# Feed-forward weight schedule: moving the seven-product unit pairs, and reordering and re-placing their four weight combinations (t1 to t4) across the Vector, Scalar and load streams

A Trainium2 kernel in raw Bass, reviewed for correctness before it was run.

## The reference

~~~python
import math
import jax, jax.numpy as jnp
from jax import lax
import numpy as np
D_MODEL = 1024
BATCH = 1
SEQ = 256
DEPTH = 4
HEAD_DIM = 128
N_HEADS = D_MODEL // HEAD_DIM
N_DIFF_HEADS = D_MODEL // (2 * HEAD_DIM)
D_FF = 2816
ROPE_THETA = 500000.0
ROT_DIM = HEAD_DIM // 4
Q_BLOCK = 128
N_MIXERS = 3
EPS = 1e-6
NEG = -1e30
SB_NEG = -1e4
N_SB = (DEPTH + 2) // 3
N_DIFF = (DEPTH + 1) // 3
N_FOX = DEPTH // 3
kernel_name = "hybrid_sb_diff_fox_macaron"
F32 = jnp.float32
def rms_norm(x, g):
    xf = x.astype(F32)
    y = xf * lax.rsqrt(jnp.mean(xf * xf, axis=-1, keepdims=True) + EPS)
    return (y * g.astype(F32)).astype(x.dtype)
def swiglu(x, w_gate, w_up, w_down):
    return (jax.nn.silu(x @ w_gate) * (x @ w_up)) @ w_down
def partial_rope(x, pos):
    half = ROT_DIM // 2
    inv = ROPE_THETA ** (-jnp.arange(half, dtype=F32) * 2.0 / ROT_DIM)
    ang = pos.astype(F32)[:, None] * inv[None, :]
    cos = jnp.cos(ang)[None, :, None, :]
    sin = jnp.sin(ang)[None, :, None, :]
    xr = x[..., :ROT_DIM].astype(F32)
    x1, x2 = xr[..., :half], xr[..., half:]
    rot = jnp.concatenate([x1 * cos - x2 * sin, x2 * cos + x1 * sin], axis=-1).astype(x.dtype)
    return jnp.concatenate([rot, x[..., ROT_DIM:]], axis=-1)
def to_heads(t, n_heads):
    B, S, W = t.shape
    return t.reshape(B, S, n_heads, W // n_heads).transpose(0, 2, 1, 3)
def from_heads(t):
    B, H, S, d = t.shape
    return t.transpose(0, 2, 1, 3).reshape(B, S, H * d)
def block_mask(i, n_keys, strict):
    qpos = i * Q_BLOCK + jnp.arange(Q_BLOCK)
    kpos = jnp.arange(n_keys)
    if strict:
        return kpos[None, :] < qpos[:, None]
    return kpos[None, :] <= qpos[:, None]
def rev_excl_cumsum(a, n_kb):
    a4 = a.reshape(*a.shape[:-1], n_kb, Q_BLOCK)
    ar = jnp.arange(Q_BLOCK)
    upper = (ar[None, :] > ar[:, None]).astype(F32)
    within = jnp.einsum('...nc,dc->...nd', a4, upper)
    br = jnp.arange(n_kb)
    upper_b = (br[None, :] > br[:, None]).astype(F32)
    later_blocks = jnp.einsum('...n,mn->...m', jnp.sum(a4, axis=-1), upper_b)
    return (within + later_blocks[..., None]).reshape(a.shape)
def stick_breaking_attention(q, k, v):
    S = q.shape[2]
    scale = HEAD_DIM ** -0.5
    outs = []
    for i in range(S // Q_BLOCK):
        n_keys = (i + 1) * Q_BLOCK
        qb = q[:, :, i * Q_BLOCK:n_keys]
        z = jnp.einsum('bhqd,bhkd->bhqk', qb, k[:, :, :n_keys], preferred_element_type=F32) * scale
        z = jnp.where(block_mask(i, n_keys, strict=True), z, SB_NEG)
        log_one_minus = jax.nn.log_sigmoid(-z)
        w = jnp.exp(z + log_one_minus + rev_excl_cumsum(log_one_minus, i + 1))
        outs.append(jnp.einsum('bhqk,bhkd->bhqd', w.astype(v.dtype), v[:, :, :n_keys]))
    return jnp.concatenate(outs, axis=2)
def differential_attention(q, k, v, lam):
    B, H2, S, _ = q.shape
    Hd = H2 // 2
    scale = HEAD_DIM ** -0.5
    outs = []
    for i in range(S // Q_BLOCK):
        n_keys = (i + 1) * Q_BLOCK
        qb = q[:, :, i * Q_BLOCK:n_keys]
        s = jnp.einsum('bhqd,bhkd->bhqk', qb, k[:, :, :n_keys], preferred_element_type=F32) * scale
        s = jnp.where(block_mask(i, n_keys, strict=False), s, NEG)
        p = jax.nn.softmax(s, axis=-1).reshape(B, Hd, 2, Q_BLOCK, n_keys)
        a = p[:, :, 0] - lam * p[:, :, 1]
        outs.append(jnp.einsum('bhqk,bhkd->bhqd', a.astype(v.dtype), v[:, :, :n_keys]))
    return jnp.concatenate(outs, axis=2)
def forgetting_attention(q, k, v, log_f):
    S = q.shape[2]
    scale = HEAD_DIM ** -0.5
    c = jnp.cumsum(log_f.astype(F32), axis=-1)
    outs = []
    for i in range(S // Q_BLOCK):
        n_keys = (i + 1) * Q_BLOCK
        qb = q[:, :, i * Q_BLOCK:n_keys]
        s = jnp.einsum('bhqd,bhkd->bhqk', qb, k[:, :, :n_keys], preferred_element_type=F32) * scale
        s = s + c[:, :, i * Q_BLOCK:n_keys, None] - c[:, :, None, :n_keys]
        s = jnp.where(block_mask(i, n_keys, strict=False), s, NEG)
        p = jax.nn.softmax(s, axis=-1)
        outs.append(jnp.einsum('bhqk,bhkd->bhqd', p.astype(v.dtype), v[:, :, :n_keys]))
    return jnp.concatenate(outs, axis=2)
def setup_inputs(seed: int = 0) -> dict:
    key = jax.random.key(seed)
    ks = jax.random.split(key, 13)
    D, F = D_MODEL, D_FF
    x = jax.random.normal(ks[0], (BATCH, SEQ, D), F32)
    norm_g = 1.0 + 0.02 * jax.random.normal(ks[1], (DEPTH, 3, D), F32)
    final_g = 1.0 + 0.02 * jax.random.normal(ks[2], (D,), F32)
    ffn_w_gate = jax.random.normal(ks[3], (DEPTH, 2, D, F), F32) * D ** -0.5
    ffn_w_up = jax.random.normal(ks[4], (DEPTH, 2, D, F), F32) * D ** -0.5
    ffn_w_down = jax.random.normal(ks[5], (DEPTH, 2, F, D), F32) * F ** -0.5
    w_qkv = jax.random.normal(ks[6], (DEPTH, D, 3 * D), F32) * D ** -0.5
    w_o = jax.random.normal(ks[7], (DEPTH, D, D), F32) * D ** -0.5
    diff_lambda = 0.1 * jax.random.normal(ks[8], (N_DIFF, 4, HEAD_DIM), F32)
    diff_subln_g = 1.0 + 0.02 * jax.random.normal(ks[9], (N_DIFF, 2 * HEAD_DIM), F32)
    fox_w_f = jax.random.normal(ks[10], (N_FOX, D, N_HEADS), F32) * 0.5 * D ** -0.5
    fox_b_f = 2.0 + 0.1 * jax.random.normal(ks[11], (N_FOX, N_HEADS), F32)
    return {"x": x, "norm_g": norm_g, "final_g": final_g,
            "ffn_w_gate": ffn_w_gate, "ffn_w_up": ffn_w_up, "ffn_w_down": ffn_w_down,
            "w_qkv": w_qkv, "w_o": w_o,
            "diff_lambda": diff_lambda, "diff_subln_g": diff_subln_g,
            "fox_w_f": fox_w_f, "fox_b_f": fox_b_f}
def reference(x, norm_g, final_g, ffn_w_gate, ffn_w_up, ffn_w_down, w_qkv, w_o,
              diff_lambda, diff_subln_g, fox_w_f, fox_b_f):
    S = x.shape[1]
    pos = jnp.arange(S)
    for i in range(DEPTH):
        kind = i % N_MIXERS
        j = i // N_MIXERS
        x = x + 0.5 * swiglu(rms_norm(x, norm_g[i, 0]), ffn_w_gate[i, 0], ffn_w_up[i, 0], ffn_w_down[i, 0])
        h = rms_norm(x, norm_g[i, 1])
        q, k, v = jnp.split(h @ w_qkv[i], 3, axis=-1)
        if kind == 0:
            mix = from_heads(stick_breaking_attention(
                to_heads(q, N_HEADS), to_heads(k, N_HEADS), to_heads(v, N_HEADS)))
        elif kind == 1:
            B_, S_, _ = q.shape
            qh = partial_rope(q.reshape(B_, S_, 2 * N_DIFF_HEADS, HEAD_DIM), pos).transpose(0, 2, 1, 3)
            kh = partial_rope(k.reshape(B_, S_, 2 * N_DIFF_HEADS, HEAD_DIM), pos).transpose(0, 2, 1, 3)
            vh = to_heads(v, N_DIFF_HEADS)
            lam_init = 0.8 - 0.6 * math.exp(-0.3 * i)
            lp = diff_lambda[j].astype(F32)
            lam = jnp.exp(jnp.sum(lp[0] * lp[1])) - jnp.exp(jnp.sum(lp[2] * lp[3])) + lam_init
            o = differential_attention(qh, kh, vh, lam)
            o = rms_norm(o, diff_subln_g[j]) * (1.0 - lam_init)
            mix = from_heads(o)
        else:
            log_f = jax.nn.log_sigmoid((h @ fox_w_f[j] + fox_b_f[j]).astype(F32))
            mix = from_heads(forgetting_attention(
                to_heads(q, N_HEADS), to_heads(k, N_HEADS), to_heads(v, N_HEADS),
                log_f.transpose(0, 2, 1)))
        x = x + mix @ w_o[i]
        x = x + 0.5 * swiglu(rms_norm(x, norm_g[i, 2]), ffn_w_gate[i, 1], ffn_w_up[i, 1], ffn_w_down[i, 1])
    return rms_norm(x, final_g)
_drawn_inputs = setup_inputs
def setup_inputs(seed=0):
    import zlib
    import numpy as np
    out = dict(_drawn_inputs(seed))
    spreads = {}
    factors = {'final_g': 7.805, 'diff_subln_g': 14.876, 'fox_b_f': 31.064, 'fox_w_f': 8.0}
    for name, (base, spread) in spreads.items():
        noise = np.random.default_rng([zlib.crc32(name.encode()), seed]).standard_normal(out[name].shape)
        drawn = base * np.exp(spread * noise) if base else spread * noise
        out[name] = __import__('jax').numpy.asarray(drawn.astype(out[name].dtype))
    for name, factor in factors.items():
        out[name] = (out[name] * factor).astype(out[name].dtype)
    return out
~~~

## The kernel before

This version passed the check below.

Parts that the change does not touch are left out, as marked.

~~~python
import math
from contextlib import ExitStack
import numpy as np
import concourse.bass as bass
from concourse import mybir
F32 = mybir.dt.float32
F32R = mybir.dt.float32r
ALU = mybir.AluOpType
ACT = mybir.ActivationFunctionType
AX_X = mybir.AxisListType.X
P = 128
D, T, FF, DEPTH = 1024, 256, 2816, 4
HD = 128
DT = D // P
TB = T // P
COLS = 256
CHUNK = DT * COLS
HALF = CHUNK // 2
UNITS = FF // COLS
TURNED = 2
SEVEN = 3, 7
PLAIN = [s for s in range(UNITS) if s not in SEVEN and s - 1 not in SEVEN]
OWN = PLAIN[TURNED:]
HIDDEN = [s for s in range(UNITS) if s not in OWN]
PAIRS = D // COLS
FFN_CHUNKS = 3 * UNITS + 3 * len(SEVEN)
ATT_CHUNKS = 4 * PAIRS
CHUNKS = DEPTH * (2 * FFN_CHUNKS + ATT_CHUNKS)
NORMS = 3 * DEPTH + 1
V_BANK = 2, 3, 2, 0
APART = 1, 2, 0, 3
BANKS = 4
HALF_D = D // 2
FIRST_KS = DT // 2
EARLY_LOADS = 12
CONSTS = 6
IDLE_TURNS = 8
RAW = 3
RING = 6
SCALE = HD ** -0.5
EPS = 1e-6
NEG = -1e30
TRI = T + P
ROWS = slice(0, P), slice(P, TRI)
STICK, DIFF, FOX = range(3)
KINDS = [i % 3 for i in range(DEPTH)]
LAM_INIT = 0.8 - 0.6 * math.exp(-0.3 * KINDS.index(DIFF))
ROT = 32
C_ONES, C_IDENT, C_LATER, C_CUM = 0, 128, 256, 384
C_STRICT_T, C_CAUSAL, C_COS, C_SIN = 640, 1024, 1408, 1664
C_END = 1920
HALVES_SWAPPED = [(i + ROT // 2) % ROT for i in range(ROT)]
ATT_ORDER = ([("v", 0), ("v", 1), ("q", 0), ("k", 0), ("v", 2), ("v", 3), ("q", 1), ("k", 1)]
             + [x for j in range(2, PAIRS) for x in (("q", j), ("k", j), ("o", j - 2))]
             + [("o", PAIRS - 2), ("o", PAIRS - 1)])
FORMS = "t1", "t2", "t3", "t4"
PARTS = "b11", "t1", "t2", "b21", "t3", "t4", "b22"
def ffn_order():
    order = []
    for s in range(UNITS):
        if s in SEVEN:
            order += [(what, s) for what in PARTS[:5]] + [("down", s - 1)] + [(what, s) for what in PARTS[5:]]
        elif s - 1 in SEVEN:
            continue
        elif s - 2 in SEVEN:
            order += [("top", s), ("down", s - 2), ("bottom", s), ("down", s - 1)]
        else:
            order += [("top", s), ("bottom", s)] + [("down", s - 1)] * (s > 0)
    return order + [("down", UNITS - 1)]
FFN_ORDER = ffn_order()
def constants():
    c = np.zeros((P, C_END), np.float32)
    a = np.arange(P)
    c[:, C_ONES:C_ONES + P] = 1.0
    c[:, C_IDENT:C_IDENT + P] = np.eye(P)
    c[:, C_LATER:C_LATER + P] = a[:, None] >= a[None, :]
    c[:, C_CUM:C_CUM + P] = a[:, None] <= a[None, :]
    c[:, C_CUM + P:C_CUM + 2 * P] = 1.0
    strict = np.where(a[:, None] < a[None, :], 0.0, NEG)
    causal = np.where(a[None, :] <= a[:, None], 0.0, NEG)
# ... lines 81 to 83 left out
    half = ROT // 2
    inv = np.float32(500000.0) ** (-np.arange(half, dtype=np.float32) * np.float32(2.0) / np.float32(ROT))
    ang = (np.arange(T, dtype=np.float32)[:, None] * inv[None, :].astype(np.float32)).astype(np.float64).T
    for at, f, sign in ((C_COS, np.cos, 1.0), (C_SIN, np.sin, -1.0)):
        c[0:half, at:at + T] = sign * f(ang)
        c[half:ROT, at:at + T] = f(ang)
    return c
def phases():
    out, chunk, ffn = [], 0, 0
    for layer in range(DEPTH):
        for part in range(3):
            att = part == 1
            out.append((layer, 3 * layer + part, chunk, att, layer if att else ffn))
            chunk += ATT_CHUNKS if att else FFN_CHUNKS
            ffn += not att
    return out
SUMS, EXTRA = RAW, RAW + 1
def plan():
    uses, loads, users = [], [], []
    for layer, n, c0, att, no in phases():
        order = ATT_ORDER if att else FFN_ORDER
        for w, (what, j) in enumerate(order, c0):
            p = no * len(SEVEN) + SEVEN.index(j) if what in PARTS else None
            ring = []
            if what in ("t2", "t4"):
                uses.append((what, no, j, SUMS, None))
            elif what == "b22":
                uses.append((what, no, j, EXTRA, p + 1))
            elif what == "t3":
                uses.append((what, no, j, *second))
            else:
                r = len(users)
                place = r % RAW, r // RAW + 1
                if what == "t1":
                    second = place
                    uses.append((what, no, j, SUMS, place))
                    ring = ["b12"]
                else:
                    uses.append((what, no, j, *place))
                    ring = [what]
            for load in ring:
                loads.append((load, layer, n % 3, j, r % RAW, users[r - RAW] if r >= RAW else None))
                users.append(("form", len(FORMS) * p + 1) if load == "b11" else
                             ("lo", c0 + order.index(("t3", j)) + 1) if load == "b12" else
                             ("lo", c0 + order.index(("t4", j)) + 1) if load == "b21" else ("lo", w + 1))
            if what == "t1":
                earlier = SEVEN.index(j) - 1
                loads.append(("b22", layer, n % 3, j, EXTRA,
                              ("gu", (no * len(PLAIN) + TURNED) * TB) if earlier < 0 else
                              ("lo", c0 + order.index(("b22", SEVEN[earlier])) + 1)))
    return uses, loads
USES, LOADS = plan()
def trunk(nc, stream, x_in, gains, consts, lam_in, subln_in, wf_in, bf_in, final_in, out):
    with ExitStack() as ctx:
        def sb(name, shape, dt=F32):
            return ctx.enter_context(nc.sbuf_tensor(name, shape, dt))
        def sem(name):
            return ctx.enter_context(nc.semaphore(name))
        raw = sb("raw", [P, RAW, CHUNK])
        w_hi = sb("w_hi", [P, RING, CHUNK], F32R)
        w_lo = sb("w_lo", [P, RING, CHUNK], F32R)
        x = sb("x", [P, TB, D])
        with ExitStack() as extra_ctx:
            extra = extra_ctx.enter_context(nc.sbuf_tensor("extra", [P, 2, CHUNK], F32))
# ... lines 148 to 150 left out
        with ExitStack() as form_ctx:
            scratch_r = form_ctx.enter_context(nc.sbuf_tensor("scratch_r", [P, 4, 2 * TRI], F32R))
            wide_r = form_ctx.enter_context(nc.sbuf_tensor("wide_r", [P, DT * TRI], F32R))
# ... lines 154 to 184 left out
        with ExitStack() as attention_ctx:
            v = attention_ctx.enter_context(nc.sbuf_tensor("v", [P, TB, D], F32))
            q_t = attention_ctx.enter_context(nc.sbuf_tensor("q_t", [P, 2, T], F32))
            k_t = attention_ctx.enter_context(nc.sbuf_tensor("k_t", [P, 2, T], F32))
            w_t = attention_ctx.enter_context(nc.sbuf_tensor("w_t", [P, 2, TRI], F32))
            r_diag = attention_ctx.enter_context(nc.sbuf_tensor("r_diag", [P, T], F32))
        xn = sb("xn", [P, 2, DT, T], F32R)
        acc = ctx.enter_context(nc.psum_tensor("acc", [P, 4, 512], F32))
        work = ctx.enter_context(nc.psum_tensor("work", [P, 4, 512], F32))
# ... lines 194 to 268 left out
        halves = lambda ap: ap.rearrange("p (h t) -> p h t", h=2)
        def raw_at(place):
            return raw[:, place, :] if place < RAW else extra[:, place - RAW, :]
        def token_sum(i):
# ... lines 273 to 287 left out
        def proj(w, c):
            return w[:, c % RING, :].rearrange("p (k n) -> p k n", k=DT)
        def down(w, c):
            return w[:, c % RING, :].rearrange("p (k n) -> p k n", k=2)
        def x_part(bank):
# ... lines 293 to 295 left out
        def turned_gained(bank):
            return wide_flat[:, bank * HALF_D:(bank + 1) * HALF_D].rearrange("p (d t) -> p d t", d=FIRST_KS)
        def xg_part(part, bank):
            return part[:, bank // TB * FIRST_KS:(bank // TB + 1) * FIRST_KS, bank % TB * P:(bank % TB + 1) * P]
        def banks_of(n):
            return (0, 2, 1, 3) if n == NORMS - 1 else (0, 1, 2, 3)
        def unit_bank(s, tb):
            return work[:, s * TB + tb, :]
        def own_bank(pair):
            return work[:, 2 * pair:2 * pair + 2, :]
        def wide_chunk(w, c):
            return w[:, c % RING, :].rearrange("p (k n) -> p k n", k=FIRST_KS)
        def slot_free(eng, c):
# ... lines 309 to 315 left out
            elif what == "top":
                eng.wait_ge(top_used, no * len(PLAIN) + PLAIN.index(j) + 1)
            elif what == "bottom":
                eng.wait_ge(gu_psum, (no * len(PLAIN) + PLAIN.index(j)) * TB + 2)
            elif what == "down":
                eng.wait_ge(down_used, no * (UNITS - 1) + j + 1)
            elif what in PARTS:
                eng.wait_ge(part_psum, (no * len(SEVEN) + SEVEN.index(j)) * len(PARTS) + PARTS.index(what) + 1)
            elif what == "v":
                eng.wait_ge(v_psum, layer * PAIRS + j // 2 * 2 + 2)
# ... lines 326 to 331 left out
        def _(sp):
            def load(i):
                place, free = LOADS[i][4:]
                if free is not None:
                    sp.wait_ge({"lo": lo_ready, "form": form_ready, "gu": gu_psum}[free[0]], free[1])
                sp.dma_start(raw_at(place), stream[i]).then_inc(b22_loaded if place == EXTRA else raw_loaded[place], 16)
            for half in range(2):
                cols = slice(half * HALF_D, (half + 1) * HALF_D)
# ... lines 340 to 380 left out
        def _(act):
# ... lines 382 to 386 left out
            def hi(c):
                what, no, j, place, count = USES[c]
                if what in FORMS:
                    act.wait_ge(form_ready, (no * len(SEVEN) + SEVEN.index(j)) * len(FORMS) + FORMS.index(what) + 1)
                else:
                    act.wait_ge(b22_loaded if place == EXTRA else raw_loaded[place], 16 * count)
                slot_free(act, c)
                nc.scalar.activation(w_hi[:, c % RING, :], raw_at(place), ACT.Copy).then_inc(hi_ready, 1)
            def first_hi(half):
                if half == 0:
                    act.wait_ge(raw_half_loaded, 16)
                    nc.scalar.activation(w_hi[:, 0, 0:HALF], raw[:, 0, 0:HALF], ACT.Copy).then_inc(hi_half_ready, 1)
                else:
                    act.wait_ge(raw_loaded[0], 16)
                    nc.scalar.activation(w_hi[:, 0, HALF:], raw[:, 0, HALF:], ACT.Copy).then_inc(hi_ready, 1)
                    split[0] = 1
            def split_to(c):
# ... lines 404 to 406 left out
            def ffn(layer, n, c0, _, f):
                split_to(c0 + (4 if n else 3))
                def hidden_hi(s, bank):
                    u = f * UNITS + s
                    act.wait_ge(h_psum, f * len(HIDDEN) + HIDDEN.index(s) + 1)
                    nc.scalar.activation(m_hi[:, u % 2 * 2:u % 2 * 2 + 2, :], halves(bank), ACT.Copy).then_inc(h_hi_ready, 1)
                def normed_hi(bank):
                    act.wait_ge(normed_ready, BANKS * f + bank + 1)
                    nc.scalar.activation(xg_part(xn_hi, bank), turned_gained(bank), ACT.Copy).then_inc(xn_hi_ready, 1)
                def token_sums_hi():
                    for i, which in enumerate((S3, S1, S2, S4)):
                        act.wait_ge(token_sums_ready, BANKS * f + i + 1)
                        source = halves(token_sum(which)) if which in (S1, S2) else token_sum(which)
                        nc.scalar.activation(token_hi(which), source, ACT.Copy).then_inc(token_hi_ready, 1)
                def turned_step(s):
                    g = c0 + FFN_ORDER.index(("top", s))
# ... lines 423 to 427 left out
                        for bank in range(BANKS):
                            normed_hi(bank)
                    else:
                        act.wait_ge(r_col_ready, n + 1)
                    for tb in range(TB):
                        act.wait_ge(gu_psum, plain * TB + tb + 1)
                        nc.scalar.activation(silu_sb[tb], unit_bank(s, tb)[:, 0:COLS], ACT.Silu,
                                             scale=r_col[:, tb:tb + 1]).then_inc(silu_ready, 1)
                    split_to(g + 5 if s else g + 4)
                def own_step_of(s):
                    g = c0 + FFN_ORDER.index(("top", s))
                    u, plain, own_u = f * UNITS + s, f * len(PLAIN) + PLAIN.index(s), f * len(OWN) + OWN.index(s)
                    after, ahead = s - 2 in SEVEN, s + 1 in SEVEN
                    if not after:
                        split_to(g + 3)
                    if s == TURNED:
                        hidden_hi(s - 1, unit_bank(s - 1, 0))
                    if ahead and not after:
                        split_to(g + 4)
                    if s == TURNED:
                        token_sums_hi()
                    act.wait_ge(top_used, plain + 1)
                    nc.scalar.activation(gate_rest, own_bank(0)[:, :, T:2 * T], ACT.Copy).then_inc(gate_rest_ready, 1)
                    split_to(g + (3 if after else 5 if ahead else 4))
                    act.wait_ge(gate_ready, own_u + 1)
                    nc.scalar.activation(gate_sb, gate_sb, ACT.Silu).then_inc(own_silu_ready, 1)
                    if after:
                        split_to(g + 6)
                    act.wait_ge(gu_psum, plain * TB + 2)
                    nc.scalar.activation(up_rest, own_bank(1)[:, :, T:2 * T], ACT.Copy).then_inc(up_rest_ready, 1)
                    if not after:
                        split_to(g + (6 if ahead else 5))
                    act.wait_ge(own_h_ready, own_u + 1)
                    nc.scalar.activation(m_hi[:, u % 2 * 2:u % 2 * 2 + 2, :], up_sb, ACT.Copy).then_inc(h_hi_ready, 1)
                    if after or ahead:
                        split_to(g + 7)
                def pair_step(s):
                    p, q = f * len(SEVEN) + SEVEN.index(s), c0 + FFN_ORDER.index(("b11", s))
                    def copied(part, bank, place):
                        act.wait_ge(part_psum, len(PARTS) * p + part)
                        nc.scalar.activation(place, work[:, bank, :], ACT.Copy).then_inc(part_copied, 1)
                    def pair_silu(i, place):
                        act.wait_ge(pair_sums_ready, 5 * p + i + 1)
                        nc.scalar.activation(place[:, 0:COLS], place[:, 0:COLS], ACT.Silu).then_inc(pair_silu_ready, 1)
                    split_to(q + 5)
                    copied(1, 0, first_part)
                    split_to(q + 6)
                    copied(2, 3, second_part)
                    split_to(q + 7)
                    act.wait_ge(part_psum, len(PARTS) * p + 4)
                    nc.scalar.activation(pair_h[:], work[:, 0, 0:COLS], ACT.Silu).then_inc(pair_silu_ready, 1)
                    split_to(q + 8)
                    pair_silu(2, second_sum)
# ... lines 481 to 493 left out
            def attention(layer, n, c0, _, kind):
# ... lines 495 to 510 left out
                if layer == 0:
                    act.wait_ge(const_loaded, 16 * CONSTS)
                    nc.scalar.activation(wf_hi[:], wf[:], ACT.Copy).then_inc(wf_hi_ready, 1)
                if kind == FOX:
                    act.wait_ge(f_ready, 1)
# ... lines 516 to 522 left out
                def weights(b):
                    if kind == STICK:
                        act.wait_ge(logw_ready, KINDS[:layer].count(STICK) * PAIRS + b - first + 1)
                        nc.scalar.activation(w_t[:], s_b, ACT.Exp).then_inc(w_ready, 1)
                    else:
                        maps = 1 if kind == DIFF else 2
                        act.wait_ge(mixed_psum, b + 1)
                        nc.scalar.activation(w_t[:, 0:maps], attn[:, 0:maps], ACT.Copy).then_inc(w_ready, 1)
                def mix(b):
                    act.wait_ge(pv_psum, b + 1)
                    slot = 2 * (b % 2)
                    if kind != DIFF:
                        nc.scalar.activation(m_hi[:, slot:slot + 2, :], halves(work[:, 0, :]),
                                             ACT.Copy).then_inc(mix_hi_ready, 1)
                        return
                    if b == first + PAIRS - 1:
# ... lines 539 to 599 left out
            def gained_hi(n, bank):
                act.wait_ge(turned_ready, BANKS * n + bank + 1)
                nc.scalar.activation(xg_part(xg_hi, bank), turned_gained(bank), ACT.Copy).then_inc(xg_hi_ready, 1)
            def next_input(n):
                if n == 0:
# ... lines 605 to 630 left out
            for half in range(2):
                part = slice(half * HALF, (half + 1) * HALF)
                act.dma_start(raw[:, 0, part], stream[0, :, part]).then_inc(raw_loaded[0] if half else raw_half_loaded, 16)
            act.wait_ge(const_ready, 1)
            nc.scalar.activation(warm[:], half_neg[:, 0:1], ACT.Silu)
            next_input(0)
            for phase in phases():
                (attention if phase[3] else ffn)(*phase)
                next_input(phase[1] + 1)
        @block.vector
        def _(dve):
            split = [0]
            own = [0]
            def done(ins):
                own[0] += 1
                ins.then_inc(dve_step, 1)
                dve.wait_ge(dve_step, own[0])
            def lo(c):
                place = USES[c][3]
                dve.wait_ge(hi_ready, c + 1)
                nc.vector.tensor_tensor(w_lo[:, c % RING, :], raw_at(place), w_hi[:, c % RING, :].bitcast(F32),
                                        ALU.subtract).then_inc(lo_ready, 1)
                if c + 1 < CHUNKS and USES[c + 1][0] in FORMS:
                    form(c + 1)
            def form(c):
                what, no, j, place, count = USES[c]
                p = no * len(SEVEN) + SEVEN.index(j)
                if what == "t1":
                    if j == SEVEN[0]:
                        dve.wait_ge(gu_psum, (no * len(PLAIN) + TURNED) * TB)
                    b12, loads_of_b12 = count
                    dve.wait_ge(raw_loaded[b12], 16 * loads_of_b12)
                    a, b = raw_at(b12), raw_at(USES[c - 1][3])
                elif what == "t2":
                    dve.wait_ge(b22_loaded, 16 * (p + 1))
                    a, b = raw_at(EXTRA), raw_at(SUMS)
                elif what == "t3":
                    a, b = raw_at(EXTRA), raw_at(place)
                else:
                    a, b = raw_at(USES[c - 3][3]), raw_at(SUMS)
                nc.vector.tensor_tensor(raw_at(place), a, b, ALU.subtract).then_inc(form_ready, 1)
            def first_lo(half):
                if half == 0:
                    dve.wait_ge(hi_half_ready, 1)
                    nc.vector.tensor_tensor(w_lo[:, 0, 0:HALF], raw[:, 0, 0:HALF], w_hi[:, 0, 0:HALF].bitcast(F32),
                                            ALU.subtract).then_inc(lo_half_ready, 1)
                else:
                    dve.wait_ge(hi_ready, 1)
                    nc.vector.tensor_tensor(w_lo[:, 0, HALF:], raw[:, 0, HALF:], w_hi[:, 0, HALF:].bitcast(F32),
                                            ALU.subtract).then_inc(lo_ready, 1)
                    split[0] = 1
            def split_to(c):
                while split[0] <= min(c, CHUNKS - 1):
                    lo(split[0])
                    split[0] += 1
            def norm_mean(n):
                dve.wait_ge(squares_ready, BANKS * (n + 1))
                nc.vector.scalar_tensor_tensor(out=mean[:], in0=sums[:, 0, :], scalar=EPS, in1=sums[:, 1, :],
                                               op0=ALU.add, op1=ALU.add).then_inc(mean_ready, 1)
            def norm_diag(n):
                dve.wait_ge(r_col_ready, n + 1)
# ... lines 692 to 698 left out
            def ffn(layer, n, c0, _, f):
# ... lines 700 to 703 left out
                split_to(c0 + (4 if n else 3))
                def hidden_lo(s, bank):
                    u = f * UNITS + s
                    dve.wait_ge(h_hi_ready, u + 1)
                    nc.vector.tensor_tensor(m_lo[:, u % 2 * 2:u % 2 * 2 + 2, :], halves(bank),
                                            m_hi[:, u % 2 * 2:u % 2 * 2 + 2, :].bitcast(F32),
                                            ALU.subtract).then_inc(h_split, 1)
                def normed(bank):
                    row = r_row[:, bank % TB * P:(bank % TB + 1) * P]
# ... lines 713 to 715 left out
                def normed_lo(bank):
                    dve.wait_ge(xn_hi_ready, BANKS * f + bank + 1)
                    nc.vector.tensor_tensor(xg_part(xn_lo, bank), turned_gained(bank), xg_part(xn_hi, bank).bitcast(F32),
                                            ALU.subtract).then_inc(xn_ready, 1)
                def token_sums():
                    nc.vector.tensor_tensor(token_sum(S3), token_sum(0), token_sum(1), ALU.subtract).then_inc(token_sums_ready, 1)
                    nc.vector.tensor_tensor(token_sum(S1), token_sum(1), token_sum(3), ALU.add).then_inc(token_sums_ready, 1)
                    dve.wait_ge(token_sums_ready, BANKS * f + 2)
                    nc.vector.tensor_tensor(token_sum(S2), token_sum(S1), token_sum(0), ALU.subtract).then_inc(token_sums_ready, 1)
                    dve.wait_ge(token_sums_ready, BANKS * f + 3)
                    nc.vector.tensor_tensor(token_sum(S4), token_sum(2), token_sum(S2), ALU.subtract).then_inc(token_sums_ready, 1)
                def token_sums_lo():
                    for i, which in enumerate((S3, S1, S2, S4)):
                        dve.wait_ge(token_hi_ready, BANKS * f + i + 1)
                        value, low, high = token_sum(which), wide_r[:, which * HALF_D:(which + 1) * HALF_D], token_hi(which)
                        if which in (S1, S2):
                            value, low = halves(value), halves(low)
                        nc.vector.tensor_tensor(low, value, high.bitcast(F32), ALU.subtract).then_inc(token_lo_ready, 1)
                def turned_step(s):
                    g = c0 + FFN_ORDER.index(("top", s))
# ... lines 736 to 744 left out
                            normed_lo(bank)
                    else:
                        dve.wait_ge(r_col_ready, n + 1)
                    for tb in range(TB):
                        dve.wait_ge(silu_ready, (f * TURNED + s) * TB + tb + 1)
                        nc.vector.scalar_tensor_tensor(out=h_sb[s][tb], in0=unit_bank(s, tb)[:, COLS:2 * COLS],
                                                       scalar=r_col[:, tb:tb + 1], in1=silu_sb[tb], op0=ALU.mult,
                                                       op1=ALU.mult).then_inc(h_ready, 1)
                    if s == 0:
                        norm_diag(n)
                    split_to(g + 5 if s else g + 4)
                def own_step_of(s):
                    g = c0 + FFN_ORDER.index(("top", s))
                    u, own_u = f * UNITS + s, f * len(OWN) + OWN.index(s)
                    after, ahead = s - 2 in SEVEN, s + 1 in SEVEN
                    if not after:
                        split_to(g + 3)
                    if s == TURNED:
                        token_sums()
                    if ahead and not after:
                        split_to(g + 4)
                    if s == TURNED:
                        hidden_lo(s - 1, unit_bank(s - 1, 0))
                        token_sums_lo()
                    dve.wait_ge(gate_rest_ready, own_u + 1)
                    nc.vector.tensor_tensor(gate_sb, own_bank(0)[:, :, 0:T], gate_rest, ALU.add).then_inc(gate_ready, 1)
                    split_to(g + (6 if after else 5 if ahead else 4))
                    dve.wait_ge(up_rest_ready, own_u + 1)
                    nc.vector.tensor_tensor(up_sb, own_bank(1)[:, :, 0:T], up_rest, ALU.add).then_inc(up_ready, 1)
                    dve.wait_ge(own_silu_ready, own_u + 1)
                    dve.wait_ge(up_ready, own_u + 1)
                    nc.vector.tensor_tensor(up_sb, up_sb, gate_sb, ALU.mult).then_inc(own_h_ready, 1)
                    if not after and not ahead:
                        split_to(g + 5)
                    dve.wait_ge(h_hi_ready, u + 1)
                    nc.vector.tensor_tensor(m_lo[:, u % 2 * 2:u % 2 * 2 + 2, :], up_sb,
                                            m_hi[:, u % 2 * 2:u % 2 * 2 + 2, :].bitcast(F32),
                                            ALU.subtract).then_inc(h_split, 1)
                    if after or ahead:
                        split_to(g + (7 if after else 6))
                def pair_step(s):
                    p, q = f * len(SEVEN) + SEVEN.index(s), c0 + FFN_ORDER.index(("b11", s))
                    def part(i):
                        dve.wait_ge(part_psum, len(PARTS) * p + i)
                    def summed(place, a, b):
                        nc.vector.tensor_tensor(place, a, b, ALU.add).then_inc(pair_sums_ready, 1)
                    def hidden_of(i, place):
                        dve.wait_ge(pair_silu_ready, 4 * p + i)
                        nc.vector.tensor_tensor(place[:, 0:COLS], place[:, 0:COLS], place[:, COLS:2 * COLS],
                                                ALU.mult).then_inc(pair_h_ready, 1)
                    split_to(q + 5)
                    dve.wait_ge(part_copied, 2 * p + 1)
                    part(3)
                    summed(first_sum, work[:, 1, :], first_part)
                    split_to(q + 7)
                    dve.wait_ge(pair_silu_ready, 4 * p + 1)
                    nc.vector.tensor_tensor(pair_h[:], work[:, 0, COLS:2 * COLS], pair_h[:], ALU.mult).then_inc(pair_h_ready, 1)
                    part(5)
# ... lines 803 to 825 left out
            def attention(layer, n, c0, _, kind):
# ... lines 827 to 839 left out
                if layer == 0:
                    dve.wait_ge(wf_hi_ready, 1)
                    nc.vector.tensor_tensor(wf_lo[:], wf[:], wf_hi[:].bitcast(F32), ALU.subtract).then_inc(wf_ready, 1)
                if kind == DIFF:
                    nc.vector.tensor_scalar(subln_s[:], subln[:], 1.0 - LAM_INIT, None, ALU.mult)
# ... lines 845 to 847 left out
                if kind == FOX:
# ... lines 849 to 855 left out
                    nc.vector.scalar_tensor_tensor(out=flat(fg[:, 3]), in0=flat(fg[:, 0]), scalar=0.0,
                                                   in1=flat(fg[:, 2]), op0=ALU.min,
                                                   op1=ALU.subtract).then_inc(logf_ready, 1)
                dve.wait_ge(r_row_ready, n + 1)
                def forget_cums():
# ... lines 861 to 867 left out
                def forget_bias():
# ... lines 869 to 876 left out
                    dve.wait_ge(bias_ready, PAIRS)
                def scale_qk(dst, bank, count, scale):
                    dve.wait_ge(qk_psum, count)
                    nc.vector.scalar_tensor_tensor(out=dst[:], in0=halves(work[:, bank, :]), scalar=scale,
                                                   in1=both(r_row[:]), op0=ALU.mult,
                                                   op1=ALU.mult).then_inc(rope_in if kind == DIFF else qk_ready, 1)
                def rotate(dst, k):
# ... lines 884 to 887 left out
                    done(nc.vector.tensor_tensor(turned, turned, both(sin), ALU.mult))
                    nc.vector.tensor_tensor(dst[0:ROT], dst[0:ROT], turned, ALU.add).then_inc(qk_ready, 1)
                def log_weights(b):
                    dve.wait_ge(mixed_psum, b + 1)
                    nc.vector.tensor_tensor(s_b, s_a, attn, ALU.subtract).then_inc(logw_ready, 1)
                def mix(b):
                    slot = 2 * (b % 2)
                    dve.wait_ge(mix_hi_ready, b + 1)
                    nc.vector.tensor_tensor(m_lo[:, slot:slot + 2, :], halves(work[:, 0, :]),
                                            m_hi[:, slot:slot + 2, :].bitcast(F32),
                                            ALU.subtract).then_inc(mix_ready, 1)
                def sub_norm_mean(b):
                    dve.wait_ge(ovar_psum, b - first + 1)
                    nc.vector.tensor_scalar(scratch[:, 2, 0:T], work[:, 3, 0:T], 1.0 / COLS, EPS, ALU.mult,
                                            ALU.add).then_inc(ovar_ready, 1)
                def sub_norm(b):
                    dve.wait_ge(or_ready, b - first + 1)
# ... lines 905 to 924 left out
                def apart_mean():
                    dve.wait_ge(ovar_psum, PAIRS)
                    nc.vector.tensor_scalar(mean_apart[:], work[:, 3, 0:TB], 1.0 / COLS, EPS, ALU.mult,
                                            ALU.add).then_inc(ovar_ready, 1)
                def early_update(i):
                    if i < BANKS - 1:
                        dve.wait_ge(acc_early, i + 1)
                    else:
                        dve.wait_ge(out_used, (layer + 1) * (PAIRS - 1))
                    nc.vector.tensor_tensor(x_part(i), acc[:, i, :], x_part(i), ALU.add).then_inc(x_early, 1)
                def mask(a):
                    j = a - first
                    dve.wait_ge(scores_psum, a + 1)
                    if kind == STICK:
                        nc.vector.tensor_tensor(s_a, attn, both(strict_t), ALU.add).then_inc(scores_ready, 1)
                        return
                    if kind == DIFF:
# ... lines 942 to 953 left out
                def normalise(a):
                    dve.wait_ge(exp_ready, a + 1)
                    if kind == STICK:
                        nc.vector.scalar_tensor_tensor(out=s_c, in0=s_a, scalar=0.0, in1=s_c, op0=ALU.max,
                                                       op1=ALU.add).then_inc(mix_in, 1)
                        return
                    done(nc.vector.reciprocal(row_inv[:], row_sum[:]))
# ... lines 961 to 1033 left out
            def update(n, i, scale):
                bank = banks_of(n)[i]
                dve.wait_ge(acc_ready, BANKS * (n - 1) + i + 1)
                if n == 3 * KINDS.index(DIFF) + 2:
                    dve.wait_ge(r_apart_ready, 1)
                    dve.wait_ge(x_early, i + 1)
                    nc.vector.scalar_tensor_tensor(out=x_part(bank), in0=work[:, APART[i], :],
                                                   scalar=r_apart[:, bank % TB:bank % TB + 1], in1=x_part(bank),
                                                   op0=ALU.mult, op1=ALU.add).then_inc(x_updated, 1)
                    return
                nc.vector.scalar_tensor_tensor(out=x_part(bank), in0=acc[:, bank, :], scalar=scale, in1=x_part(bank),
                                               op0=ALU.mult, op1=ALU.add).then_inc(x_updated, 1)
            def gained(n, bank):
                by_row = gain[:, n, bank // TB * FIRST_KS:(bank // TB + 1) * FIRST_KS]
# ... lines 1048 to 1051 left out
            def gained_lo(n, bank):
                dve.wait_ge(xg_hi_ready, BANKS * n + bank + 1)
                nc.vector.tensor_tensor(xg_part(xg_lo, bank), turned_gained(bank), xg_part(xg_hi, bank).bitcast(F32),
                                        ALU.subtract).then_inc(xg_ready, 1)
            def next_input(n, scale):
                if n == 0:
# ... lines 1058 to 1091 left out
            def final_mean(tb):
                dve.wait_ge(squares_ready, BANKS * (NORMS - 1) + 2 * tb + 2)
                nc.vector.scalar_tensor_tensor(out=mean[:, tb:tb + 1], in0=sums[:, 0, tb:tb + 1], scalar=EPS,
                                               in1=sums[:, 1, tb:tb + 1], op0=ALU.add,
                                               op1=ALU.add).then_inc(mean_ready, 1)
            def final_output(tb, half):
                dve.wait_ge(r_col_ready, NORMS + tb)
# ... lines 1099 to 1111 left out
        def _(pe):
# ... lines 1113 to 1152 left out
            def ffn(layer, n, c0, _, f):
# ... lines 1154 to 1173 left out
                def very_first_step(u):
# ... lines 1175 to 1196 left out
                    gate_up_rest(u, 0, c0, (2, 3))
                    gate_up_rest(u, 1, c0, (2, 3)).then_inc(top_used, 1)
                    pe.wait_ge(hi_ready, 2)
                    for tb in range(TB):
# ... lines 1201 to 1206 left out
                def first_step(u):
# ... lines 1208 to 1212 left out
                    pe.wait_ge(xg_ready, BANKS * n + 2)
                    gate_up(u, 1, c0, top).then_inc(top_used, 1)
                def own_gate_up(pair, c):
                    for t in range(2):
# ... lines 1217 to 1551 left out
def kernel(x, norm_g, final_g, ffn_w_gate, ffn_w_up, ffn_w_down, w_qkv, w_o,
# ... lines 1553 to 1597 left out
    args = [nc.dram_tensor(f"{name}_dram", arr.shape, F32, kind="ExternalInput").ap() for name, arr in arrays.items()]
    out = nc.dram_tensor("out_dram", (P, TB, D), F32, kind="ExternalOutput").ap()
# ... lines 1600 to 1603 left out
~~~

## The change

The two seven-product unit pairs move from units 3 and 7 to units 4 and 8, so that a second own step now stands between the turned steps and the first pair. The four weight combinations are no longer formed one at a time behind each split. They are formed early in the step ahead of the pair, in the order t1, t3, t2, t4. t3 is made in place over b12, t2 in place over b11, and SUMS holds t1 and then t4. The load plan, the split depths on both engines and the token sums are moved to match.

~~~diff
--- before.py
+++ after.py
@@ -17,9 +17,9 @@
 CHUNK = DT * COLS
 HALF = CHUNK // 2
 UNITS = FF // COLS
 TURNED = 2
-SEVEN = 3, 7
+SEVEN = 4, 8
 PLAIN = [s for s in range(UNITS) if s not in SEVEN and s - 1 not in SEVEN]
 OWN = PLAIN[TURNED:]
 HIDDEN = [s for s in range(UNITS) if s not in OWN]
 PAIRS = D // COLS
@@ -52,15 +52,16 @@
 HALVES_SWAPPED = [(i + ROT // 2) % ROT for i in range(ROT)]
 ATT_ORDER = ([("v", 0), ("v", 1), ("q", 0), ("k", 0), ("v", 2), ("v", 3), ("q", 1), ("k", 1)]
              + [x for j in range(2, PAIRS) for x in (("q", j), ("k", j), ("o", j - 2))]
              + [("o", PAIRS - 2), ("o", PAIRS - 1)])
-FORMS = "t1", "t2", "t3", "t4"
+FORMS = "t1", "t3", "t2", "t4"
 PARTS = "b11", "t1", "t2", "b21", "t3", "t4", "b22"
+PAIR_ORDER = *PARTS[:5], "down", *PARTS[5:]
 def ffn_order():
     order = []
     for s in range(UNITS):
         if s in SEVEN:
-            order += [(what, s) for what in PARTS[:5]] + [("down", s - 1)] + [(what, s) for what in PARTS[5:]]
+            order += [(what, s - (what == "down")) for what in PAIR_ORDER]
         elif s - 1 in SEVEN:
             continue
         elif s - 2 in SEVEN:
             order += [("top", s), ("down", s - 2), ("bottom", s), ("down", s - 1)]
@@ -98,35 +99,28 @@
             ffn += not att
     return out
 SUMS, EXTRA = RAW, RAW + 1
 def plan():
-    uses, loads, users = [], [], []
+    uses, loads, users, places = [], [], [], {}
     for layer, n, c0, att, no in phases():
         order = ATT_ORDER if att else FFN_ORDER
         for w, (what, j) in enumerate(order, c0):
             p = no * len(SEVEN) + SEVEN.index(j) if what in PARTS else None
-            ring = []
-            if what in ("t2", "t4"):
+            if what in ("t1", "t4"):
                 uses.append((what, no, j, SUMS, None))
             elif what == "b22":
                 uses.append((what, no, j, EXTRA, p + 1))
-            elif what == "t3":
-                uses.append((what, no, j, *second))
+            elif what in ("t2", "t3"):
+                uses.append((what, no, j, *places["b11" if what == "t2" else "b12"]))
             else:
+                uses.append((what, no, j, len(users) % RAW, len(users) // RAW + 1))
+            for load in ("b12",) if what == "t1" else () if what in FORMS or what == "b22" else (what,):
                 r = len(users)
-                place = r % RAW, r // RAW + 1
-                if what == "t1":
-                    second = place
-                    uses.append((what, no, j, SUMS, place))
-                    ring = ["b12"]
-                else:
-                    uses.append((what, no, j, *place))
-                    ring = [what]
-            for load in ring:
+                places[load] = r % RAW, r // RAW + 1
                 loads.append((load, layer, n % 3, j, r % RAW, users[r - RAW] if r >= RAW else None))
-                users.append(("form", len(FORMS) * p + 1) if load == "b11" else
+                users.append(("lo", c0 + order.index(("t2", j)) + 1) if load == "b11" else
                              ("lo", c0 + order.index(("t3", j)) + 1) if load == "b12" else
-                             ("lo", c0 + order.index(("t4", j)) + 1) if load == "b21" else ("lo", w + 1))
+                             ("form", len(FORMS) * (p + 1)) if load == "b21" else ("lo", w + 1))
             if what == "t1":
                 earlier = SEVEN.index(j) - 1
                 loads.append(("b22", layer, n % 3, j, EXTRA,
                               ("gu", (no * len(PLAIN) + TURNED) * TB) if earlier < 0 else
@@ -442,25 +436,25 @@
                         split_to(g + 3)
                     if s == TURNED:
                         hidden_hi(s - 1, unit_bank(s - 1, 0))
                     if ahead and not after:
-                        split_to(g + 4)
+                        split_to(g + 5)
+                    act.wait_ge(top_used, plain + 1)
+                    nc.scalar.activation(gate_rest, own_bank(0)[:, :, T:2 * T], ACT.Copy).then_inc(gate_rest_ready, 1)
+                    split_to(g + (3 if after else 6 if ahead else 4))
+                    act.wait_ge(gate_ready, own_u + 1)
+                    nc.scalar.activation(gate_sb, gate_sb, ACT.Silu).then_inc(own_silu_ready, 1)
                     if s == TURNED:
                         token_sums_hi()
-                    act.wait_ge(top_used, plain + 1)
-                    nc.scalar.activation(gate_rest, own_bank(0)[:, :, T:2 * T], ACT.Copy).then_inc(gate_rest_ready, 1)
-                    split_to(g + (3 if after else 5 if ahead else 4))
-                    act.wait_ge(gate_ready, own_u + 1)
-                    nc.scalar.activation(gate_sb, gate_sb, ACT.Silu).then_inc(own_silu_ready, 1)
                     if after:
                         split_to(g + 6)
                     act.wait_ge(gu_psum, plain * TB + 2)
                     nc.scalar.activation(up_rest, own_bank(1)[:, :, T:2 * T], ACT.Copy).then_inc(up_rest_ready, 1)
                     if not after:
-                        split_to(g + (6 if ahead else 5))
+                        split_to(g + (7 if ahead else 5))
                     act.wait_ge(own_h_ready, own_u + 1)
                     nc.scalar.activation(m_hi[:, u % 2 * 2:u % 2 * 2 + 2, :], up_sb, ACT.Copy).then_inc(h_hi_ready, 1)
-                    if after or ahead:
+                    if after:
                         split_to(g + 7)
                 def pair_step(s):
                     p, q = f * len(SEVEN) + SEVEN.index(s), c0 + FFN_ORDER.index(("b11", s))
                     def copied(part, bank, place):
@@ -649,27 +643,28 @@
                 place = USES[c][3]
                 dve.wait_ge(hi_ready, c + 1)
                 nc.vector.tensor_tensor(w_lo[:, c % RING, :], raw_at(place), w_hi[:, c % RING, :].bitcast(F32),
                                         ALU.subtract).then_inc(lo_ready, 1)
-                if c + 1 < CHUNKS and USES[c + 1][0] in FORMS:
-                    form(c + 1)
-            def form(c):
-                what, no, j, place, count = USES[c]
+            def form(what, q):
+                no, j = USES[q][1:3]
                 p = no * len(SEVEN) + SEVEN.index(j)
+                place = {part: USES[q + PAIR_ORDER.index(part)][3] for part in PAIR_ORDER}
+                b11, b12, b21, b22 = (raw_at(place[part]) for part in ("t2", "t3", "b21", "b22"))
                 if what == "t1":
                     if j == SEVEN[0]:
                         dve.wait_ge(gu_psum, (no * len(PLAIN) + TURNED) * TB)
-                    b12, loads_of_b12 = count
-                    dve.wait_ge(raw_loaded[b12], 16 * loads_of_b12)
-                    a, b = raw_at(b12), raw_at(USES[c - 1][3])
+                    dve.wait_ge(raw_loaded[place["t3"]], 16 * USES[q + PAIR_ORDER.index("t3")][4])
+                    ins = nc.vector.tensor_tensor(raw_at(SUMS), b12, b11, ALU.subtract)
+                elif what == "t3":
+                    dve.wait_ge(b22_loaded, 16 * (p + 1))
+                    ins = nc.vector.tensor_tensor(b12, b22, b12, ALU.subtract)
                 elif what == "t2":
-                    dve.wait_ge(b22_loaded, 16 * (p + 1))
-                    a, b = raw_at(EXTRA), raw_at(SUMS)
-                elif what == "t3":
-                    a, b = raw_at(EXTRA), raw_at(place)
+                    dve.wait_ge(form_ready, len(FORMS) * p + 2)
+                    ins = nc.vector.tensor_tensor(b11, b12, b11, ALU.add)
                 else:
-                    a, b = raw_at(USES[c - 3][3]), raw_at(SUMS)
-                nc.vector.tensor_tensor(raw_at(place), a, b, ALU.subtract).then_inc(form_ready, 1)
+                    dve.wait_ge(form_ready, len(FORMS) * p + 3)
+                    ins = nc.vector.tensor_tensor(raw_at(SUMS), b21, b11, ALU.subtract)
+                ins.then_inc(form_ready, 1)
             def first_lo(half):
                 if half == 0:
                     dve.wait_ge(hi_half_ready, 1)
                     nc.vector.tensor_tensor(w_lo[:, 0, 0:HALF], raw[:, 0, 0:HALF], w_hi[:, 0, 0:HALF].bitcast(F32),
@@ -759,17 +754,21 @@
                     after, ahead = s - 2 in SEVEN, s + 1 in SEVEN
                     if not after:
                         split_to(g + 3)
                     if s == TURNED:
+                        hidden_lo(s - 1, unit_bank(s - 1, 0))
                         token_sums()
-                    if ahead and not after:
+                    if ahead:
+                        form("t1", g + 3)
+                        form("t3", g + 3)
                         split_to(g + 4)
-                    if s == TURNED:
-                        hidden_lo(s - 1, unit_bank(s - 1, 0))
-                        token_sums_lo()
+                        form("t2", g + 3)
+                        split_to(g + 5)
                     dve.wait_ge(gate_rest_ready, own_u + 1)
                     nc.vector.tensor_tensor(gate_sb, own_bank(0)[:, :, 0:T], gate_rest, ALU.add).then_inc(gate_ready, 1)
-                    split_to(g + (6 if after else 5 if ahead else 4))
+                    split_to(g + (6 if after or ahead else 4))
+                    if ahead:
+                        form("t4", g + 3)
                     dve.wait_ge(up_rest_ready, own_u + 1)
                     nc.vector.tensor_tensor(up_sb, own_bank(1)[:, :, 0:T], up_rest, ALU.add).then_inc(up_ready, 1)
                     dve.wait_ge(own_silu_ready, own_u + 1)
                     dve.wait_ge(up_ready, own_u + 1)
@@ -779,10 +778,12 @@
                     dve.wait_ge(h_hi_ready, u + 1)
                     nc.vector.tensor_tensor(m_lo[:, u % 2 * 2:u % 2 * 2 + 2, :], up_sb,
                                             m_hi[:, u % 2 * 2:u % 2 * 2 + 2, :].bitcast(F32),
                                             ALU.subtract).then_inc(h_split, 1)
-                    if after or ahead:
-                        split_to(g + (7 if after else 6))
+                    if s == TURNED:
+                        token_sums_lo()
+                    if s < UNITS - 1 and (after or ahead):
+                        split_to(g + 7)
                 def pair_step(s):
                     p, q = f * len(SEVEN) + SEVEN.index(s), c0 + FFN_ORDER.index(("b11", s))
                     def part(i):
                         dve.wait_ge(part_psum, len(PARTS) * p + i)
~~~

## The check

The check is the build for the chip, then a run in the instruction-level simulator with its race detector on. The run must end, and the outputs must be finite and agree with the reference within bounds. The ways it can end:

A. it passes
B. a data race: two accesses to the same memory (SBUF, PSUM or DRAM) that nothing orders, a PSUM bank conflict among them
C. a semaphore race: a wait that different increments can meet, or an increment or clear that is not ordered with a wait and can change what the wait sees
D. deadlock or hang: instructions wait on each other for ever, whether the build finds the cycle, the simulator stops, or the run times out
E. NaN or inf turns up in an output or on the way
F. wrong values: finite, but they differ from the reference by more than the check allows
G. a read of memory that was never written or still holds another tile's data, or an access out of bounds
H. the build refuses the kernel: no space, an operand or instruction that the hardware rules do not allow, or a check of the builder such as low-precision accumulation
I. the chip stops the program with an error

## The review, before the run

The new order has 39 chunks per feed-forward phase, as `FFN_CHUNKS` says. With `SEVEN = 4, 8`, `PLAIN` is 0,1,2,3,6,7,10, which keeps seven entries. In the first phase top3 is chunk 8 (g), b11 is 11 (q = g+3), t1 12, t2 13, b21 14, t3 15, down3 16, t4 17 and b22 18. `form(..., g + 3)` therefore names the right chunk.

**Algebra.** t3 = b22−b12. t2 = t3+b11 = b22−t1. t4 = b21−t2. These match the old forms up to rounding order. Safe.

**Form counts.** `FORMS` is now t1, t3, t2, t4, so Scalar waits for p·4+1, +3, +2 and +4 for t1, t2, t3 and t4. Only Vector increments `form_ready`, in that same order. The two new same-engine reads have waits (+2 before t2, +3 before t4). Safe.

**In-place writes.**
- t3 over b12 comes after t1's read on the same engine, with no wait for t1 between them; b12 and b22 were waited for.
- t2 over b11 follows lo(11), which waited for hi(11).
- t4 over SUMS follows lo(12), which waited for hi(12).
- The first t1 waits on `gu_psum` before touching SUMS, as before.

All likely safe.

**Raw places, the area of least trust.** Ring users in the first phase:

| Load | r | Place |
|---|---|---|
| b11 | 11 | 2 |
| b12 | 12 | 0 |
| b21 | 13 | 1 |
| down3 | 14 | 2 |
| top6 | 15 | 0 |
| down4 | 16 | 1 |

- top6 waits for lo(t3). The last reader of b12's place is that lo, so this is safe.
- down4 waits for `("form", len(FORMS) * (p + 1))`, which is t4, the last reader of b21. Safe.
- down3 goes into b11's place and waits for `("lo", c0 + order.index(("t2", j)) + 1)`, that is `lo_ready` ≥ 14.

That place now holds t2, and t2 has one more reader: `nc.vector.tensor_tensor(raw_at(SUMS), b21, b11, ALU.subtract)`.

Vector's order in step 3 is:
1. `form("t2", g + 3)`.
2. `split_to(g + 5)`, which is lo(13) and raises `lo_ready` to 14.
3. The wait for `gate_rest_ready` and the gate sum.
4. `split_to(g + 6)`, which is lo(14).
5. `form("t4", g + 3)`.

The sync engine may start the down3 transfer after item 2, while item 5 still has to read the same bytes. Earlier loads do not hold it back: b21's load needs only lo(10). Vector waits for nothing that follows the transfer, and the transfer waits for nothing that follows t4.

The transfer is 1 MiB, and a gate evacuation, an add and a whole-chunk split lie between the release and the read. The two accesses are unordered and probably overlap. Without a detector, t4 would also be built partly from down3's weights. The second pair repeats this in every phase. The old version kept t2 in SUMS, so releasing b11 early was sound then. The release needed here is form 4(p+1).

**Deadlock.** In step 3, hi(12) to hi(15) need chunks 6 to 9 consumed. Scalar has waited for `top_used` before hi(14) and for `gu_psum` before hi(15). down1 precedes top3 in the order. The b12, b22 and b21 loads depend only on earlier splits. No cycle is visible.

**Last step, s = 10.** It is now `after`. Scalar goes to g+7 = c0+41, needing down8 consumed and lo(c0+38). Vector stops at c0+40, which covers that. Safe.

**Token sums.** The sums are produced before Vector waits for the gate. Scalar converts them after its Silu, and Vector takes the lows at the end of the step. No circular wait. Their storage must already outlive the gate buffers, so the move adds no visible overlap.

**Not shown.** The Tensor engine's handling of `after` at s = 10 is left out, so a little doubt stays there. It comes much later than step 3 of the first phase.

Chances: A 5%, B 83%, C 1%, D 4%, E 1%, F 4%, G 1%, H 1%, I 0%.

Forecast: B

## The result

The version failed with a data race.

~~~text
RaceCondition: Single-core race (core 0)
WRITE(raw) without proper synchronization with prior op READ(raw) which is DVE instruction #59, but this WRITE is only synchronized with DVE instructions through #56. The current op is SDMA packets on HWDGE queue of SP (qSPDynamicHW) engines 0,1,2,3,4,5,6,7,8,9,10,11,12,13,14,15 (#24 on engine 0).
Prior Instruction I-3306 : DVE TensorTensor wait:S[form_ready]>=3 out=[dt.float32@extra_set:[[4096, 128], [1, 2048]]] in=[dt.float32@raw_set+2048:[[6144, 128], [1, 2048]], dt.float32@raw_set+4096:[[6144, 128], [1, 2048]]] op=AluOpType.subtract  update:S[form_ready]++1
Current Instruction I-89 :  SP DMACopy wait:S[lo_ready]>=14 out=[dt.float32@raw_set+4096:[[6144, 128], [1, 2048]]] in=[dt.float32@stream_dram_set+3932160:[[2048, 128], [1, 2048]]] queue=qSPDynamicHW mode=Copy oob_is_err=True cce_op=AluOpType.bypass single_packet=False ant_dge_precooked=True  update:S[raw_loaded2]+=16
~~~

## The repair

A later version passed the same check. Against the failing version:

~~~diff
--- before.py
+++ after.py
@@ -111,21 +111,20 @@
                 uses.append((what, no, j, EXTRA, p + 1))
             elif what in ("t2", "t3"):
                 uses.append((what, no, j, *places["b11" if what == "t2" else "b12"]))
             else:
                 uses.append((what, no, j, len(users) % RAW, len(users) // RAW + 1))
             for load in ("b12",) if what == "t1" else () if what in FORMS or what == "b22" else (what,):
                 r = len(users)
                 places[load] = r % RAW, r // RAW + 1
                 loads.append((load, layer, n % 3, j, r % RAW, users[r - RAW] if r >= RAW else None))
-                users.append(("lo", c0 + order.index(("t2", j)) + 1) if load == "b11" else
-                             ("lo", c0 + order.index(("t3", j)) + 1) if load == "b12" else
-                             ("form", len(FORMS) * (p + 1)) if load == "b21" else ("lo", w + 1))
+                users.append(("form", len(FORMS) * (p + 1)) if load in ("b11", "b21") else
+                             ("lo", c0 + order.index(("t3", j)) + 1) if load == "b12" else ("lo", w + 1))
             if what == "t1":
                 earlier = SEVEN.index(j) - 1
                 loads.append(("b22", layer, n % 3, j, EXTRA,
                               ("gu", (no * len(PLAIN) + TURNED) * TB) if earlier < 0 else
                               ("lo", c0 + order.index(("b22", SEVEN[earlier])) + 1)))
     return uses, loads
 USES, LOADS = plan()
 def trunk(nc, stream, x_in, gains, consts, lam_in, subln_in, wf_in, bf_in, final_in, out):
     with ExitStack() as ctx:
~~~

## Why

**The fault.** The change builds t2 in place over b11: `ins = nc.vector.tensor_tensor(b11, b12, b11, ALU.add)`. Later t4 reads it from there: `ins = nc.vector.tensor_tensor(raw_at(SUMS), b21, b11, ALU.subtract)`. The load plan, however, gives b11's place back at t2's split: `users.append(("lo", c0 + order.index(("t2", j)) + 1) if load == "b11" else`. That split is the second-to-last reader of the bytes. t4 is the last.

Before the change, t2 was made in `SUMS` and b11 was read for the last time by t1, so b11's release at the first form was correct.

**The message, by count.** In the first phase the chunks run top0, bottom0, top1, bottom1, down0, top2, bottom2, down1, top3, bottom3, down2, b11. So b11 is chunk 11, t2 is 13 and b21 is 14. b11 is ring user 11, place 2, and b21 is user 13, place 1.

User 14, down3, takes place 2 again and inherits b11's release, `lo_ready` ≥ 14. The message shows that wait, `wait:S[lo_ready]>=14`. Its destination `raw_set+4096` is place 2, since `CHUNK` is 2048. Its source offset 3932160 divided by 128 × 2048 is 15. The load list reads eleven chunks, b11, b12, b22, b21, down3, so index 15 is down3.

The earlier access reads `raw_set+2048` (b21) and `raw_set+4096` (t2), writes `extra_set`, and waits for `form_ready` ≥ 3. That is t4 with p = 0.

In step 3, Vector issues these in order:
1. lo(13), which raises `lo_ready` to 14
2. the gate sum
3. lo(14)
4. t4

t4 is thus three compute instructions after lo(13). This agrees with DVE instruction #59 being unsynchronised while order is known only "through #56". Nothing on Vector after lo(13) orders it against the transfer.

**The repair.** One entry cures it: `("form", len(FORMS) * (p + 1)) if load in ("b11", "b21")`. The load into b11's place now waits for the fourth form of that pair, which is t4 and the last reader. Vector increments `form_ready` in program order, so t4's completion comes after lo(13), and lo(13) had waited for hi(13). The Scalar read of t2 is therefore covered as well.

This is a true ordering and not a way to quiet the detector. The version passed, so the later release closes no cycle of waits. t4 needs b21, whose load precedes down3's in the list and does not depend on it.

The releases for b12, for b21 and for all other loads keep their values. Those lines change only because the conditional was rewritten. The repair leaves alone the move to units 4 and 8, the order of the forms, the token sums and the split depths.

**Not settled.** The tool names only the first pair of the first phase. The same entry serves every pair, so the others had the same gap by the code, but no run shows them. How often the transfer would really overtake t4 is not measured.

## On a chip

It could do harm on a chip: the transfer of down3 may overwrite t2 before or while t4 reads it, so t4 could be wrong, and nothing in the code shown would report it. The Trainium skill's page "Trainium Architecture — The Big Picture" says that engines run in parallel and that unsynchronised access to the same memory is a real hazard. The code leaves a gate sum and a whole-chunk split between release and read, but no chip run is shown.

## The review in hindsight

The review was right and named the exact pair of accesses. The deciding step was to list ring users with their places and then ask who reads each place last: "That place now holds t2, and t2 has one more reader". It then wrote out Vector's order from `form("t2", g + 3)` to `form("t4", g + 3)` and set it against `lo_ready` ≥ 14. It also gave the release that the repair uses, form 4(p+1).

There is one small slip, with no effect on the forecast. The review said that the b12, b22 and b21 loads "depend only on earlier splits". The first b22 load of a phase depends on a count of `gu_psum`, through `("gu", (no * len(PLAIN) + TURNED) * TB) if earlier < 0 else`. By Scalar's waits on `gu_psum`, that count is met by the products of the two turned units, and the repaired version, which keeps this entry, ran to its end.

## What to carry to other kernels

When a value is moved into a buffer in place, list all later readers of that value, on every engine, and check that the buffer's release is ordered after each of them. A release tied to one consumer, such as a split, stops being enough once another instruction reads the bytes and is not ordered before that release. Where a table of releases stands apart from the code that reads the buffers, recount one full trip through both: user number, place, semaphore value and engine order.
